# A change to a kernel

A Trainium2 kernel in Tile. Each change is traced through the code before it is run; then its result is given, and at the end why.

## The inputs

From the reference program:

~~~python
D_MODEL = 1024
BATCH = 1
SEQ = 256
DEPTH = 2
CHUNK = 64
N_A_LAYERS = DEPTH // 2
N_B_LAYERS = DEPTH - N_A_LAYERS
GMLP_BLOCK = 128
GMLP_WIDTH = D_MODEL
GMLP_GROUPS = 8
GMLP_GROUP_DIM = GMLP_WIDTH // GMLP_GROUPS
N_HEADS = 16
HEAD_DIM = D_MODEL // N_HEADS
LEFT_CHUNKS = 8
BAND = (LEFT_CHUNKS + 1) * CHUNK
PAD = LEFT_CHUNKS * CHUNK
REL_CLIP = 128
REL_SIZE = 2 * REL_CLIP + 1
D_FF = ((8 * D_MODEL // 3 + 127) // 128) * 128
CONV_WIDTH = 3
EPS = 1e-6
NEG_INF = -1e30
PLE_DIM = 256
SB_HEADS = 8
SB_HEAD_DIM = 64
SB_WIDTH = SB_HEADS * SB_HEAD_DIM
RW_HEADS = 8
RW_HEAD_DIM = 64
RW_WIDTH = RW_HEADS * RW_HEAD_DIM
RW_DECAY_LORA = 64
RW_AAA_LORA = 64
RW_GATE_LORA = 160
RW_GN_EPS = 64e-5
RW_IN = 3 * RW_WIDTH + RW_DECAY_LORA + RW_AAA_LORA + RW_GATE_LORA
HYB_IN = 3 * SB_WIDTH + RW_IN
HYB_OUT = SB_WIDTH + RW_WIDTH
MLA_HEADS = 16
MLA_NOPE = 64
MLA_ROPE = 32
MLA_V = 64
MLA_Q_RANK = 384
MLA_KV_RANK = 256
MLA_DOWN = MLA_Q_RANK + MLA_KV_RANK + MLA_ROPE
def setup_inputs(seed=0):
    out = dict(first_inputs(seed))
    for name, value in second_inputs(seed + 1).items():
        if name != "x":
            out[name + "_2"] = value
    return out
def setup_inputs(seed=0):
    import zlib
    import numpy as np
    out = dict(_drawn_inputs(seed))
    spreads = {}
    factors = {'a_v_norm_g': 5.007,
     'a_b_s': 7.592,
     'kv_norm_g': 8.0,
     'b_norm_g': 8.0,
     'f_conv_b': 5.26,
     'ffn_conv_b_2': 8.0,
     'ple_gate_norm_2': 5.866,
     'rw_a0_2': 4.227,
     'rw_k_k_2': 2.999,
     'rw_ln_w_2': 3.168,
     'rw_ln_b_2': 8.0,
     'mla_q_norm_2': 8.0,
     'mla_kv_norm_2': 5.198}
    for name, (base, spread) in spreads.items():
        noise = np.random.default_rng([zlib.crc32(name.encode()), seed]).standard_normal(out[name].shape)
        drawn = base * np.exp(spread * noise) if base else spread * noise
        out[name] = __import__('jax').numpy.asarray(drawn.astype(out[name].dtype))
    for name, factor in factors.items():
        out[name] = (out[name] * factor).astype(out[name].dtype)
    return out
~~~

## The kernel

This version passes the check below. Parts that the changes do not touch are left out, as marked.

~~~python
import math
from collections import deque
from contextlib import ExitStack, contextmanager
import numpy as np
import concourse.bass as bass
import concourse.tile as tile
from concourse import mybir
F32 = mybir.dt.float32
F32R = mybir.dt.float32r
I32 = mybir.dt.int32
AF = mybir.ActivationFunctionType
ALU = mybir.AluOpType
AX = mybir.AxisListType
E = mybir.EngineType
NOSYNC = mybir.DependencyInfo(mybir.DependencyClass.NoSync, mybir.DependencyReason.DATA)
PSUM = bass.MemoryType.PSUM
P = 128
S = 256
D = 1024
KD = D // P
FF = 2816
KF = FF // P
CT = 8
HT = 2
LOOK = 2
NEG = -1e30
# ... lines 27 to 49 left out
def _shape_consts():
# ... lines 51 to 55 left out
    diag = np.where(i[None, :] <= i[:, None], 0.0, NEG).astype(f)
# ... lines 57 to 75 left out
    km = np.zeros((P, P), f)
# ... lines 77 to 80 left out
    cols = np.zeros((P, 8), f)
    cols[:, 0] = inv[i % 16]
    for e, (c0, s0) in enumerate(((64, 96), (32, 0))):
        ph, a, one = np.zeros(P), np.zeros(P), np.ones(P)
        ph[c0:c0 + 32] = math.pi / 2
        a[c0:c0 + 32] = 1.0
        a[s0:s0 + 32] = sgn
        one[c0:c0 + 32] = 0.0
        one[s0:s0 + 32] = 0.0
        cols[:, 1 + 3 * e], cols[:, 2 + 3 * e], cols[:, 3 + 3 * e] = ph, a, one
    c["rope"] = cols
    return c
CONSTS = _shape_consts()
CGROUP = {
    "c0": ["ident", "ones", "hones"],
# ... lines 96 to 101 stand in the diff
class Sums:
    def __init__(self, net, tag="sqa"):
        self.net, self.tag, self.acc = net, tag, None
    def add(self, h, scale=1.0):
        net = self.net
        sq = net.t(net.sp, [P, S], self.tag if self.acc is None else "sq")
        net.nc.scalar.activation(sq, h, AF.Square, scale=scale)
        if self.acc is not None:
            a2 = net.t(net.sp, [P, S], self.tag)
            net.nc.vector.tensor_tensor(a2, self.acc, sq, ALU.add)
            sq = a2
        self.acc = sq
    def total(self, ps):
        for t in range(2):
            self.net.mm(ps[:, t:t + 1], self.acc[:, t * P:t * P + P], self.net.cst["ones"][:, 0:1])
    def mean(self, dim):
        net = self.net
        ps = net.pa([P, 2])
        self.total(ps)
        x = net.t(net.sp, [P, 2], "msq")
# ... lines 122 to 134 stand in the diff
        self.dg = self.net.diag(self.rT)
    def spread(self):
        self.rb = self.net.bcast(dg=self.dg)
    def pair(self):
        return self.rb.unsqueeze(1).to_broadcast([P, 2, S])
class Last:
    def __init__(self, net, p):
        self.net, self.p, self.sq, self.n = net, p, [], 0
        self.hg = net.t(p, [P, KD, S], "hg", bufs=1)
        self.ps = net.po([P, 2])
# ... lines 145 to 170 stand in the diff
            net.mm(ps, net.cst["ones"], dg[:, t])
            for k in range(2):
                o = net.t(self.p, [P, KD // 2, P], "out", bufs=4)
                ks = slice(k * KD // 2, (k + 1) * KD // 2)
                v.tensor_tensor(o, self.hg[:, ks, t * P:t * P + P], ps.unsqueeze(1).to_broadcast([P, KD // 2, P]), ALU.mult)
                (net.nc.sync, net.nc.scalar)[k].dma_start(out=out[:, ks, t], in_=o)
class Hidden:
    def __init__(self, net, p):
        self.net, self.p, self.H, self.pr = net, p, [], None
# ... lines 180 to 191 left out
    def last(self, x, y):
        self.product(x, y)
        self.high()
        self.low()
class Embed:
    def __init__(self, net, l, p):
        self.net, self.l, self.p = net, l, p
        pt = net.t(p, [P, 2, S], "ple_p", bufs=1)
        net.nc.sync.dma_start(out=pt, in_=net.d["p"][l])
        self.X = [net.split_plain(pt[:, k]) for k in range(2)]
        self.E, self.sums = [], Sums(net, "sqb")
    def step(self, i):
        net = self.net
# ... lines 205 to 223 left out
class Net:
# ... lines 225 to 233 left out
        self.raw = pool("raw", 4)
        self.whp = pool("whp", 3)
        self.wlp = pool("wlp", 3)
        self.sp = pool("sp", 2)
        self.xp = pool("xp", KD)
        self.side = 0
# ... lines 240 to 246 left out
        self.cst = {}
# ... lines 248 to 251 left out
    def t(self, pool, shape, tag, dt=F32, **k):
        return pool.tile(shape, dt, tag=tag, name=self.uid(tag), **k)
    def pg(self, shape=(P, 512)):
        return self.t(self.psg, list(shape), "g")
    def ps(self, shape):
        return self.t(self.pss, list(shape), "s")
    def pt(self, shape):
        return self.t(self.pst, list(shape), "t")
    def po(self, shape):
        return self.t(self.pso, list(shape), "o")
    def pa(self, shape=(P, 512)):
        self.turn ^= 1
        return (self.ps if self.turn else self.pt)(shape)
    def mm(self, out, lhsT, rhs, start=True, stop=True):
        self.nc.tensor.matmul(out, lhsT=lhsT, rhs=rhs, start=start, stop=stop, skip_group_check=True)
# ... lines 267 to 275 left out
    def col(self, name, idx=(0,), j=0):
        o = VOFF[name, idx] + j
        return self.vec[:, o:o + 1]
    def cols(self, name, idx=(0,), n=KD):
        o = VOFF[name, idx]
        return self.vec[:, o:o + n]
    def _chunk(self, c):
# ... lines 283 to 285 left out
        raw = self.t(self.raw, [P, CT * P], "raw")
# ... lines 287 to 289 left out
        parts = [slice(o, o + n) for o in range(0, CT * P, n)]
# ... lines 291 to 296 left out
    def after(self, ins):
        if self.fence is not None:
            self.tc.add_manual_dep(ins.ins, self.fence.ins.name, NOSYNC, reason="order")
    def w(self, name, idx, k0, cols, n=1):
        i = len(self.spec)
        c, o = divmod(i, CT)
        assert o + n <= CT
        for k in range(c, c + 1 + LOOK):
            self._chunk(k)
        for k in range(n):
            self.spec.append((name, idx, k0, cols(k) if callable(cols) else cols))
        hi, lo = self.chunks[c]
        return hi[:, o * P:(o + n) * P], lo[:, o * P:(o + n) * P]
    def gemm_tile(self, X, ps, name, idx, cols, first=True, k0=0, ks=None, n=None):
        n = n or len(X)
        for k in range(*(ks or (0, n))):
            xh, xl = X[k]
            wh, wl = self.w(name, idx, k0 + k * P, cols)
            self.mm(ps, wh, xh, start=first and k == 0, stop=False)
            self.mm(ps, wh, xl, start=False, stop=False)
            self.mm(ps, wl, xh, start=False, stop=k == n - 1)
    def gemm_pair(self, X, ps, name, idx, parts, late=False, mid=None):
        n = len(X)
        for ks in ((0, n - 1), (n - 1, n)) if late else ((0, n),):
            for j, cols in enumerate(parts):
                if mid and j:
                    mid()
# ... lines 324 to 334 stand in the diff
                self.mm(ps2[t], xl[:, ts], wh, start=False, stop=False)
                self.mm(ps2[t], xh[:, ts], wl, start=False, stop=k == n - 1)
    @contextmanager
    def phase(self, name, xbufs=1):
        self.side ^= 1
        with self.tc.tile_pool(name=name, bufs=2, side="right" if self.side else "left", reuse_waits="tile") as p:
            self.p, self.xbufs = p, xbufs
            yield p
    def xtile(self, own=True):
        if own:
            return [self.t(self.p, [P, S], n, F32R, bufs=self.xbufs) for n in ("xh", "xl")]
        return [self.t(self.xp, [P, S], n, F32R) for n in ("xh", "xl")]
    def split(self, h, gain, own=True):
        xh, xl = self.xtile(own)
        self.nc.scalar.activation(xh, h, AF.Copy, scale=gain)
        self.nc.vector.scalar_tensor_tensor(xl, h, gain, xh.bitcast(F32), ALU.mult, ALU.subtract)
        return xh, xl
    def enter(self, gains):
        n = Norm(self, gains)
        n.scale()
        n.spread()
        return n.X, n.rT, n.rb
    def split_plain(self, src, xh=None, xl=None):
        if xh is None:
            xh, xl = self.xtile()
# ... lines 360 to 362 left out
    def newton(self, x, n, out=None, alone=False):
        v, sp = self.nc.vector, self.sp
# ... lines 365 to 374 left out
        for k in range(3):
            v.scalar_tensor_tensor(a, y, -0.5, y, ALU.mult, ALU.mult)
            v.tensor_tensor(b, a, x, ALU.mult)
            last = v.scalar_tensor_tensor(ys[k], b, 1.5, y, ALU.add, ALU.mult)
# ... lines 379 to 382 left out
    def stats(self, tiles, dim):
        sums = Sums(self)
        for h in tiles:
            sums.add(h)
        rT = self.newton(sums.mean(dim), 2)
        return rT, self.bcast(rT)
    def diag(self, rT):
        dg = self.t(self.sp, [P, 2, P], "dg")
        for t in range(2):
            self.nc.vector.tensor_scalar(dg[:, t], self.cst["ident"], rT[:, t:t + 1], None, ALU.mult)
        return dg
    def bcast(self, rT=None, dg=None):
        dg = self.diag(rT) if dg is None else dg
        ps = self.pa([P, S])
        self.mm(ps, self.cst["ones"], dg.rearrange("p a b -> p (a b)"))
        rb = self.t(self.sp, [P, S], "rb", bufs=3)
        self.nc.scalar.copy(rb, ps)
        return rb
    def add_h(self, i, ps):
        self.nc.vector.tensor_tensor(self.h[i], ps, self.h[i], ALU.add)
    def proj_residual(self, X, name, idx, tiles=range(KD), late=False):
        if late:
            ps = self.pg([P, 2, S])
            self.gemm_pair(X, ps, name, idx, [((i * P, P),) for i in tiles[0:2]], late=True)
            for j in range(2):
                self.add_h(tiles[j], ps[:, j])
            tiles = tiles[2:]
        for i in tiles:
            ps = self.pg([P, S])
            self.gemm_tile(X, ps, name, idx, ((i * P, P),))
            self.add_h(i, ps)
# ... lines 414 to 426 left out
    def gmlp(self):
        nc, d = self.nc, self.d
        v, a = nc.vector, nc.scalar
        nm = Norm(self, self.cols("a_norm_g"), 2)
        X = nm.X
        with self.phase("gmlp", 8) as p, self.pe_order():
# ... lines 433 to 458 left out
            x2 = self.t(p, [P, 2], "vms2")
# ... lines 460 to 489 left out
            def gate(*groups):
                for g in groups:
                    s2 = self.t(p, [P, S], "gs2")
                    v.tensor_tensor(s2, M[g], U[g], ALU.mult)
                    G.append(self.split_plain(s2))
# ... lines 495 to 500 left out
            up(6, 1)
            gate(4, 5)
            mix(6)
# ... lines 504 to 574 stand in the diff
                r = slice(64 * e, 64 * e + 64)
                if b == 0:
                    self.mm(po[r], vh[e][0], wts[e][:, 0:256], stop=False)
# ... lines 578 to 584 stand in the diff
            tile = {}
            plan = {(0, 1): [lambda: self.tc.keep_in_program_order(self.nc.scalar.preload_act_table(func))], (0, 13): [nm.scale], (1, 11): [nm.spread]}
            def put(i, n, f, j):
                plan.setdefault((i, n), []).append(lambda: f(j, tile[j]))
# ... lines 589 to 591 left out
            for i in range(3, KF):
                for n, f in zip((0, 1, 9), stages):
                    put(i, n, f, i - 1)
            for i in range(KF):
                tile[i] = self.pg([P, 2, S])
                cols = [(((j * KF + i) * P, P),) for j in range(2)]
                for n, (j, k) in enumerate(steps if i else sorted(steps, key=lambda x: x[1] == KD - 1)):
                    for f in plan.get((i, n), ()):
# ... lines 600 to 615 stand in the diff
        nm = Norm(self, self.cols("f_norm_g", (l,)))
        with self.phase(f"ffn1_{l}") as p:
            pads = [self.t(p, [P, 2, S + 2], f"pad{i}", bufs=1) for i in range(3)]
            for t in pads:
                nc.gpsimd.memset(t[:, :, 0:2], 0.0)
            hid = Hidden(self, p)
            C = {}
            def scaled(i, ps):
                v.tensor_tensor(pads[i % 3][:, :, 2:], ps, nm.pair(), ALU.mult)
                if i > 1:
                    hid.product(*C.pop(i - 1))
            def conv(i, ps):
                if i == 1:
                    hid.product(*C.pop(0))
                cc, pad = [], pads[i % 3]
                cw = lambda k, j: self.col("f_conv_w", (l, k), j * KF + i)
                for j in (1, 0):
                    c0 = self.t(p, [P, S], "c0", bufs=3)
# ... lines 634 to 649 left out
    def between(self, step):
        v, sp, B = self.nc.vector, self.sp, self.btw
# ... lines 652 to 654 left out
            self.tc.keep_in_program_order(v.tensor_tensor(g, gf, self.cols("attn_norm_2", (0,)), ALU.mult))
# ... lines 656 to 661 left out
        if step == 1:
            ps = self.pa([P, 4])
            for k in range(2):
                B["sums"][k].total(ps[:, 2 * k:2 * k + 2])
            x = self.t(sp, [P, 4], "msq4", bufs=1)
            y = self.t(sp, [P, 2], "msq")
            v.tensor_scalar(x[:, 0:2], ps[:, 0:2], 1.0 / D, EPS, ALU.mult, ALU.add)
            v.tensor_scalar(y, x[:, 0:2], EPS, None, ALU.mult)
            v.scalar_tensor_tensor(x[:, 2:4], ps[:, 2:4], 1.0 / D, y, ALU.mult, ALU.add)
            B["r"] = self.newton(x, 4, alone=True)
            B["rT"] = B["r"][:, 2:4]
            B["dg"] = self.diag(B["rT"])
        if step == 2:
            B["rb"] = self.bcast(dg=B["dg"])
        if step == 3:
# ... lines 677 to 687 stand in the diff
            hid = Hidden(self, p)
            C = {}
            def scaled(i, ps):
                v.tensor_tensor(pads[i % 3][:, :, 2:], ps, nm.pair(), ALU.mult)
                if i > 1:
                    hid.product(C.pop(i - 1), pads[(i - 1) % 3][:, 0, 2:])
            def conv(i, ps):
                if i == 1:
                    hid.product(C.pop(0), pads[0][:, 0, 2:])
                pad = pads[i % 3]
                cw = lambda k: self.col("ffn_conv_w_2", (l, k), i)
                c0 = self.t(p, [P, S], "c0", bufs=3)
                a.activation(c0, pad[:, 1, 2:], AF.Identity, bias=self.col("ffn_conv_b_2", (l,), i), scale=cw(2))
                hid.high()
                c1 = self.t(p, [P, S], "c1", bufs=3)
                v.scalar_tensor_tensor(c1, pad[:, 1, 1:S + 1], cw(1), c0, ALU.mult, ALU.add)
                C[i] = self.t(p, [P, S], "c2", bufs=3)
                v.scalar_tensor_tensor(C[i], pad[:, 1, 0:S], cw(0), c1, ALU.mult, ALU.add)
            def act(i, ps):
                hid.low()
                ge = self.t(p, [P, S], "sg")
                a.activation(ge, C[i], AF.Gelu)
# ... lines 710 to 716 stand in the diff
                if last:
                    last.write()
# ... lines 719 to 725 stand in the diff
            return ps
        def gate(i, n, ps):
            z = self.t(p, [P, 2, S], "ple_z")[:, 0:n]
            v.tensor_tensor(z, ps, nm.pair()[:, 0:n], ALU.mult)
            th = self.t(p, [P, 2, S], "ple_t")[:, 0:n]
            a.activation(th, z, AF.Tanh, scale=0.5)
            ge = self.t(p, [P, 2, S], "ple_g")[:, 0:n]
            v.scalar_tensor_tensor(ge, th, 1.0, E[i // 2][:, i % 2:i % 2 + n], ALU.add, ALU.mult)
# ... lines 734 to 739 stand in the diff
        second = product(2, 2)
        nm.spread()
        gate(0, 2, first)
        gate(2, 2, second)
# ... lines 744 to 750 stand in the diff
        v, a, g = nc.vector, nc.scalar, nc.gpsimd
        self.between(0)
        with self.phase("hyb") as p:
            self.hybrid_body(p, self.btw["X"])
    def hybrid_body(self, p, X):
        nc, d, cst = self.nc, self.d, self.cst
        v, a, g = nc.vector, nc.scalar, nc.gpsimd
        self.load_consts(p, "c1")
        NTM, NST, NB2 = 10, 5, 18
        f1 = lambda dt=F32: self.t(p, [P, S], "f1", dt, bufs=20)
        tm = lambda *sh: self.t(p, list(sh) or [P, S], "tm", bufs=NTM)
        b2 = lambda *sh: self.t(p, [P, *sh], "b2", bufs=NB2)
        st = lambda: self.t(p, [P, 384], "st", bufs=NST)
# ... lines 764 to 777 left out
        pads = [one(f"rpad{i}", P, 2, S + 1) for i in range(2)]
# ... lines 779 to 784 left out
        E = one("E", P, 4, 4, 65)
# ... lines 786 to 795 left out
        R = dict(kx={}, rx={}, vx={}, gl={}, qa={}, kv={}, kr={}, vr={}, ENL={}, TA={}, KP={}, KR={}, BK={}, GR={}, GB={},
                 MA={}, Y={}, Y2={}, Z={}, W={}, G1={}, BG={}, bo={}, BV={}, BT={}, ST={}, YC={}, OB={}, out={}, ps={}, ps2={})
        cnt = [0]
        def mixed(step, *parts):
            n, key = len(parts), parts[0][0]
# ... lines 801 to 803 left out
                self.gemm_tile(X, R["ps"][key][:, step], "hyb_w_in_2", (0,), parts[step][1], first=step == 0)
# ... lines 805 to 807 left out
            v.tensor_tensor(pad[:, 0:n, 1:], R["ps"][key], self.btw["rb"].unsqueeze(1).to_broadcast([P, n, S]), ALU.mult)
# ... lines 809 to 958 left out
            v.tensor_tensor(R["W"][q], ps, bc8(f"lev{l}"), ALU.mult)
# ... lines 960 to 968 left out
        def val(j):
            ps = self.pa([P, 4, 2, 64])
            x = R["vx"][j]
            for c in range(4):
                cs = slice(c * 64, c * 64 + 64)
                self.mm(ps[64:128, c, 0], x[0:64, cs], cst["ident"][0:64, 0:64])
                self.mm(ps[0:64, c, 1], x[64:128, cs], cst["ident"][64:128, 64:128])
            a.copy(SV[64:128, j, :, 0], ps[64:128, :, 0])
            a.copy(SV[0:64, j, :, 1], ps[0:64, :, 1])
            ps = self.pa([P, S])
            self.mm(ps, cst["bones"], R["KP"][j])
            R["bo"][j] = f1()
            v.tensor_tensor(R["bo"][j], ps, x, ALU.mult)
# ... lines 982 to 1092 left out
            v.scalar_tensor_tensor(q, ps, 0.125, self.btw["rb"], ALU.mult, ALU.mult)
# ... lines 1094 to 1118 left out
        def sz(j, e):
# ... lines 1120 to 1122 left out
            th = st()
            a.activation(th, ps, AF.Tanh, scale=0.5)
            sg = th
            v.scalar_tensor_tensor(sg, th, 1.0, cst["sbmask"], ALU.add, ALU.mult)
            b = st()
# ... lines 1128 to 1130 left out
            v.tensor_tensor_scan(ex[:, 130:386], b[:, 128:384], b[:, 128:384], 1.0, ALU.mult, ALU.bypass)
            w = sg
            v.tensor_tensor(w[:, 0:128], sg[:, 0:128], ex[:, 0:128], ALU.mult)
            v.tensor_tensor(w[:, 128:384], sg[:, 128:384], ex[:, 129:385], ALU.mult)
# ... lines 1135 to 1143 stand in the diff
            X = dict(enumerate(OA)) if ks[1] == 4 else OA + [R["OB"][k] for k in range(4)]
            self.gemm_tile(X, R["out"][q][:, j], "hyb_w_out_2", (0,), (((2 * q + j) * P, P),), first=j == 0, ks=ks, n=KD)
        def pp(q, j):
            out(q, j, (0, 4))
# ... lines 1148 to 1158 stand in the diff
        for t in range(n):
            self.nc.tensor.transpose(ps[:, t * P:t * P + P], r[:, t * 8:t * 8 + 8], self.cst["ident"])
        o = self.t(p, [8, 2 * P], "rows", bufs=1)[:, 0:n * P]
        self.nc.scalar.copy(o, ps)
        return o
# ... lines 1164 to 1284 stand in the diff
            self.gmlp()
        if "f0" in stages:
            self.ffn1(0)
        if "att" in stages:
            self.attention_block1()
        if "f1" in stages:
# ... lines 1291 to 1300 stand in the diff
            for i in range(KD):
                self.nc.sync.dma_start(out=self.d["out"][:, i * S:i * S + S], in_=self.h[i])
def pack_weights(inputs, spec, nchunks):
    wall = np.zeros((nchunks, P, CT, P), np.float32)
    for i, (name, idx, k0, pieces) in enumerate(spec):
# ... lines 1306 to 1308 left out
        for j in idx:
            w = w[j]
        c, o = divmod(i, CT)
        at = 0
        for c0, n in pieces:
# ... lines 1314 to 1317 left out
def pack_inputs(inputs):
# ... lines 1319 to 1322 left out
    for name, idx, n in VECS:
# ... lines 1324 to 1336 left out
    dg = inputs["b_rel_bias"][0][:, np.clip(q - k, -128, 128) + 128]
    of = inputs["b_rel_bias"][0][:, np.clip(q + P - k, -128, 128) + 128]
# ... lines 1339 to 1347 left out
def build(nc, inputs, stages=None, nchunks=NCH):
# ... lines 1349 to 1370 left out
~~~

## The check

Each version is built for the chip and then run in the instruction-level simulator with its race detector on. The run must end, and the outputs must be finite and agree with the reference within bounds. A version can fail by a data race, a semaphore race, a deadlock, NaN or inf, wrong values, a read of memory that it has not written, or a refusal by the build. The simulator fills memory that was never written with NaN and refuses most reads of bytes that still belong to an earlier tile. Tile gives a tile its slot at its first write; tiles of one tag take their slots in the order in which the code first writes them, while other ready work may be reordered; a deadlock over slots is found when the kernel is built.

## Change 1, to the kernel above

~~~diff
--- before.py
+++ after.py
@@ -96,6 +96,21 @@
     "c1": ["sbmask", "anti", "bones", "sel", "reset", "gmask", "amask", "eye64", "lev4", "lev5"],
     "c2": ["causal", "kmap", "rope"],
 }
+ATT_ORDER = """
+val.0.0 val.0.1 val.0.2 val.0.3 val.0.4 val.0.5 val.0.6 val.0.7 val.1.0 ns val.1.1 val.1.2 val.1.3 val.1.4 val.1.5
+val.1.6 nb val.1.7 vev.0 vev.1 xq k.0 q.0 k.1 s.0.0 s.0.1 q.1 t.0.0 t.0.1 k.2 pv.0 s.1.0 s.1.1 t.1.0 q.2 t.1.1 pv.1
+s.2.0 s.2.1 k.3 t.2.0 q.3 t.2.1 pv.2 s.3.0 s.3.1 k.4 t.3.0 q.4 t.3.1 pv.3 s.4.0 s.4.1 k.5 t.4.0 q.5 t.4.1 pv.4 s.5.0
+s.5.1 k.6 t.5.0 q.6 t.5.1 pv.5 s.6.0 s.6.1 k.7 t.6.0 q.7 t.6.1 pv.6 s.7.0 s.7.1 oa.0 t.7.0 oa.1 t.7.1 pv.7 ob.0 ob.1
+oa.2 ob.2 oa.3 ob.3 oa.4 ob.4 oa.5 ob.5 oa.6 ob.6 oa.7 ob.7
+"""
+MLA_ORDER = """
+dn.0.0.0.7 dn.0.1.0.7 dn.0.0.7.8 dn.0.1.7.8 dn.1.0 ns dn.1.1.0.5 nb ev.0 xkv dn.1.1.5.8 ev.1 dn.2.0 dn.2.1 nkv val.0.0
+val.0.1 ev.2 xq vev.0 val.1.0 val.1.1 nq vev.1 kr bkv k.0 bq q.0.0 q.0.1 k.1 s.0.0 s.0.1 q.1.0 q.1.1 k.2 s.1.0 s.1.1
+t.0.0 t.0.1 q.2.0 pv.0 t.1.0 q.2.1 t.1.1 s.2.0 s.2.1 pv.1 k.3 q.3.0 q.3.1 t.2.0 t.2.1 k.4 s.3.0 pv.2 s.3.1 q.4.0 q.4.1
+t.3.0 t.3.1 pv.3 s.4.0 s.4.1 k.5 q.5.0 q.5.1 t.4.0 s.5.0 t.4.1 s.5.1 pv.4 k.6 q.6.0 q.6.1 t.5.0 s.6.0 t.5.1 pv.5 s.6.1
+k.7 q.7.0 q.7.1 oa.0 t.6.0 s.7.0 t.6.1 s.7.1 pv.6 t.7.0 oa.1 t.7.1 pv.7 ob.0 ob.1 oa.2 ob.2 oa.3 ob.3 oa.4 ob.4 oa.5
+ob.5 oa.6 ob.6 oa.7 ob.7
+"""
 HYB_ORDER = """
 kx.0.0 btw.1 kx.0.1 btw.2 kx.0.2 kx.1.0 kx.1.1 kx.1.2 wal.0 wal.1 wal.2 rx.0.0 rx.0.1 rx.0.2 kn.0 kn.1 kn.2 kn.3 rx.1.0 rx.1.1 rx.1.2 lora_.0 lora_.1 knf vx.0.0 vx.0.1 vx.0.2 lora_.2 lora_.3 prep.0 prep.1 vx.1.0 vx.1.1 vx.1.2 prep.2 gp.0 gl.0 gl.2 prep.3 gp.1 qa.0 am.0 gp.2 qa.1 gp.3 am.1 invl qa.2 val.0 val.1 bv.0 qa.3 val.2 val.3 bv.1 kv.0.0 kv.0.1 kv.0.2 invc kv.0.3 kv.0.4 kv.0.5 kv.0.6 kv.0.7 bt.0.0 bt.1.0 bt.0.1 bt.1.1 invs jk.0 kv.1.0 jk.1 kv.1.1 jk.2 jk.3 kv.1.2 lw_.4.0 sz.0.0 lw_.4.1 kv.1.3 ly.0 sz.0.1 ly.1 kv.1.4 lz.0 sz.1.0 lz.1 kv.1.5 lw_.5.0 sz.1.1 lw_.5.1 kv.1.6 lz.0 kv.1.7 lz.1 btw.3 gt.0 ck.0 jv.0 ct.0 jv.1 gt.1 cs_.0 gt.2 cy.0 ck.1 sp.0 ct.1 sz.2.0 cs_.1 sz.2.1 cy.1 ck.2 sp.1 ct.2 sz.3.0 cs_.2 gn.0 sz.3.1 cy.2 ck.3 gv.0 sp.2 ct.3 gvf.0 gt.3 sp.3 cy.3 ob.0.0 pp.0.0 gn.1 pp.0.1 gv.1 ob.1.0 pp.1.0 pp.1.1 pp.2.0 gvf.1 pp.2.1 ob.0.1 ob.1.1 pf.0.0 pf.0.1 pf.1.0 pf.1.1 pf.2.0 pf.2.1 pf.3.0.0 pf.3.1.0
 """
@@ -122,13 +137,13 @@
         net.nc.vector.tensor_scalar(x, ps, 1.0 / dim, EPS, ALU.mult, ALU.add)
         return x
 class Norm:
-    def __init__(self, net, gains, n=KD):
-        self.net, self.gains, self.sums, self.X = net, gains, Sums(net), []
+    def __init__(self, net, gains, n=KD, own=False):
+        self.net, self.gains, self.own, self.sums, self.X = net, gains, own, Sums(net), []
         self.take(0, n)
     def take(self, i0, i1):
         for i in range(i0, i1):
             h = self.net.h[i]
-            self.X.append(self.net.split(h, self.gains[:, i:i + 1], False))
+            self.X.append(self.net.split(h, self.gains[:, i:i + 1], self.own))
             self.sums.add(h)
     def scale(self):
         self.rT = self.net.newton(self.sums.mean(D), 2)
@@ -145,26 +160,31 @@
     def add(self, i, n):
         net = self.net
         h = net.hh[i // HT][:, i % HT:i % HT + n]
-        sq = net.t(self.p, [P, 2, S], "hsq")[:, 0:n]
+        sq = net.t(self.p, [P, 2, S], "hsq", bufs=3)[:, 0:n]
         net.nc.scalar.activation(sq, h, AF.Square)
         self.sq += [sq[:, j] for j in range(n)]
         for j in range(n):
             net.nc.scalar.activation(self.hg[:, i + j], h[:, j], AF.Copy, scale=net.col("final_norm_2", (), i + j))
-    def total(self):
+    def total(self, n):
         net = self.net
-        for x in self.sq:
+        for x in self.sq[self.n:n]:
             for t in range(2):
                 net.mm(self.ps[:, t:t + 1], x[:, t * P:t * P + P], net.cst["ones"][:, 0:1], start=self.n + t == 0,
                        stop=self.n == KD - 1)
             self.n += 1
-        self.sq = []
     def write(self):
         net = self.net
         v = net.nc.vector
-        self.total()
+        self.total(KD)
         x = net.t(net.sp, [P, 2], "msq")
         v.tensor_scalar(x, self.ps, 1.0 / D, EPS, ALU.mult, ALU.add)
-        dg = net.diag(net.newton(x, 2))
+        y, z, w, r = (net.t(net.sp, [P, 2], f"nwy2_{k}") for k in (0, 1, 2, 0))
+        net.nc.scalar.activation(y, x, AF.Sqrt)
+        v.reciprocal(z, y)
+        v.scalar_tensor_tensor(w, z, -0.5, z, ALU.mult, ALU.mult)
+        v.tensor_tensor(w, w, x, ALU.mult)
+        v.scalar_tensor_tensor(r, w, 1.5, z, ALU.add, ALU.mult)
+        dg = net.diag(r)
         out = net.d["out"].rearrange("p (i t s) -> p i t s", i=KD, t=2)
         for t in range(2):
             ps = net.pa([P, P])
@@ -324,11 +344,11 @@
                 self.gemm_tile(X, ps[:, j], name, idx, cols, first=j == 0, ks=ks)
     def pe_order(self):
         return self.tc.manual_schedule(engines={E.PE})
-    def gemm_rows(self, X, ps2, name, idx, c0, ks=None, n=None):
+    def gemm_rows(self, X, ps2, name, idx, c0, ks=None, n=None, cols=lambda c0, j: ((c0 + j * P, P),)):
         n = n or len(X)
         for k in range(*(ks or (0, n))):
             xh, xl = X[k]
-            wh, wl = self.w(name, idx, k * P, lambda j: ((c0 + j * P, P),), 4)
+            wh, wl = self.w(name, idx, k * P, lambda j: cols(c0, j), 4)
             for t in range(2):
                 ts = slice(t * P, t * P + P)
                 self.mm(ps2[t], xh[:, ts], wh, start=k == 0, stop=False)
@@ -504,71 +524,98 @@
             up(7, 1)
             gate(6, 7)
             self.proj_residual(G, "a_w_out", (0,), late=True)
+    def steps(self, order, env):
+        with self.pe_order():
+            for step in order.split():
+                name, *args = step.split(".")
+                env[name](*(int(x) for x in args))
+    def value_steps(self, p, X, name, idx, cols, scale):
+        vv = [self.t(p, [P, D], "vv") for _ in range(2)]
+        ps2 = {}
+        def val(hf, k):
+            if k == 0:
+                ps2[hf] = [(self.pa if hf else self.pg)() for _ in range(2)]
+            self.align(4)
+            self.gemm_rows(dict(enumerate(X)), ps2[hf], name, idx, hf, (k, k + 1), len(X), cols)
+        def vev(hf):
+            for t in range(2):
+                self.nc.scalar.activation(vv[t][:, hf * 512:hf * 512 + 512], ps2[hf][t], AF.Copy, scale=scale()[:, t:t + 1])
+        return vv, val, vev
+    def head_steps(self, p, parts, vv, name, idx):
+        nc = self.nc
+        v, a = nc.vector, nc.scalar
+        W, WT, O, out = {}, {}, [], {}
+        def s(i, e):
+            q, k, bias = parts(i, e)
+            ps = self.ps([P, 384])
+            self.mm(ps[:, 0:128], q[:, 0:P], k[:, 0:P])
+            self.mm(ps[:, 128:384], q[:, P:S], k)
+            s_ = self.t(p, [P, 384], "s", bufs=3)
+            m = self.t(p, [P, 2], "m", bufs=4)
+            x = self.t(p, [P, 384], "e", bufs=3)
+            l = self.t(p, [P, 2], "l", bufs=4)
+            blocks = (slice(0, 128), slice(128, 384))
+            for j, c in enumerate(blocks):
+                v.tensor_tensor_reduce(s_[:, c], ps[:, c], bias[:, c], -1.0, 3e38, ALU.add, ALU.min, m[:, j:j + 1])
+            for j, c in enumerate(blocks):
+                a.activation(x[:, c], s_[:, c], AF.Exp, bias=m[:, j:j + 1], scale=-1.0, accum_out=l[:, j:j + 1])
+            rl = self.t(p, [P, 2], "rl", bufs=4)
+            v.reciprocal(rl, l)
+            pn = self.t(p, [P, 384], "pn", bufs=4)
+            v.tensor_scalar(pn[:, 0:128], x[:, 0:128], rl[:, 0:1], None, ALU.mult)
+            a.activation(pn[:, 128:384], x[:, 128:384], AF.Copy, scale=rl[:, 1:2])
+            W[i, e] = pn
+        def t(i, e):
+            WT[i, e] = self.turned(p, W[i, e], (0, 1, 2), "wt", 4)
+        def pv(i):
+            self.pv_heads([WT[i, e] for e in range(2)],
+                          [[x[:, i * P + 64 * e:i * P + 64 * e + 64] for x in vv] for e in range(2)], O)
+        def oa(i):
+            out[i] = self.pg([P, S])
+            self.gemm_tile(dict(enumerate(O)), out[i], name, idx, ((i * P, P),), ks=(0, KD - 2), n=KD)
+        def ob(i):
+            self.gemm_tile(O, out[i], name, idx, ((i * P, P),), ks=(KD - 2, KD))
+            self.add_h(i, out[i])
+        return dict(s=s, t=t, pv=pv, oa=oa, ob=ob)
     def attention_block1(self):
         nc, d = self.nc, self.d
         v, a = nc.vector, nc.scalar
-        Xk, rT, rb = self.enter(self.cols("kv_norm_g", ()))
+        nm = Norm(self, self.cols("kv_norm_g", ()))
         with self.phase("att1", 16) as p:
-            vv = [self.t(p, [P, D], "vv") for _ in range(2)]
-            for hf in range(2):
-                ps2 = [self.pg() for _ in range(2)]
-                self.gemm_rows(Xk, ps2, "w_kv", (), D + hf * 512)
-                for t in range(2):
-                    a.activation(vv[t][:, hf * 512:hf * 512 + 512], ps2[t], AF.Copy, scale=rT[:, t:t + 1])
-            bg = self.cols("b_norm_g")
-            Xq = [self.split(h, bg[:, i:i + 1]) for i, h in enumerate(self.h)]
-            O = []
-            bias = None
-            for i in range(KD):
+            vv, val, vev = self.value_steps(p, nm.X, "w_kv", (), lambda hf, j: ((D + hf * 512 + j * P, P),), lambda: nm.rT)
+            Xq, K, Q, B = [], {}, {}, {}
+            def xq():
+                bg = self.cols("b_norm_g")
+                for i, h in enumerate(self.h):
+                    Xq.append(self.split(h, bg[:, i:i + 1]))
+            def k(i):
                 ps = self.pg([P, S])
-                self.gemm_tile(Xk, ps, "w_kv", (), ((i * P, P),))
-                k = self.t(p, [P, S], "k", bufs=3)
-                v.tensor_tensor(k, ps, rb, ALU.mult)
+                self.gemm_tile(nm.X, ps, "w_kv", (), ((i * P, P),))
+                K[i] = self.t(p, [P, S], "k", bufs=3)
+                v.tensor_tensor(K[i], ps, nm.rb, ALU.mult)
+            def q(i):
                 ps = self.pg([P, S])
                 self.gemm_tile(Xq, ps, "b_w_q", (0,), ((i * P, P),))
-                q = self.t(p, [P, S], "q", bufs=3)
-                v.scalar_tensor_tensor(q, ps, 0.125, rb, ALU.mult, ALU.mult)
+                Q[i] = self.t(p, [P, S], "q", bufs=3)
+                v.scalar_tensor_tensor(Q[i], ps, 0.125, nm.rb, ALU.mult, ALU.mult)
                 if i % 2 == 0:
-                    bias = self.t(p, [P, 4, 384], "bias")
-                    nc.gpsimd.dma_start(out=bias, in_=d["bias"][i // 2])
-                    for s in (0, 256):
-                        nc.gpsimd.memset(bias[0:64, :, s + 64:s + 128], NEG)
-                W = [self.softmax_head(p, q[r], k[r], bias[:, 2 * (i % 2) + e])
-                     for e, r in enumerate((slice(0, 64), slice(64, 128)))]
-                self.pv_heads(p, W, [[x[:, i * P + 64 * e:i * P + 64 * e + 64] for x in vv] for e in range(2)],
-                              O, (0, 1, 2), "wt", 4)
-            self.proj_residual(O, "b_w_o", (0,))
-    def softmax_head(self, p, q, k, bias):
-        nc = self.nc
-        v, a = nc.vector, nc.scalar
-        ps = self.ps([P, 384])
-        self.mm(ps[:, 0:128], q[:, 0:P], k[:, 0:P])
-        self.mm(ps[:, 128:384], q[:, P:S], k)
-        s = self.t(p, [P, 384], "s", bufs=3)
-        m = self.t(p, [P, 2], "m", bufs=4)
-        e = self.t(p, [P, 384], "e", bufs=3)
-        l = self.t(p, [P, 2], "l", bufs=4)
-        parts = (slice(0, 128), slice(128, 384))
-        for i, c in enumerate(parts):
-            v.tensor_tensor_reduce(s[:, c], ps[:, c], bias[:, c], -1.0, 3e38, ALU.add, ALU.min, m[:, i:i + 1])
-        for i, c in enumerate(parts):
-            a.activation(e[:, c], s[:, c], AF.Exp, bias=m[:, i:i + 1], scale=-1.0, accum_out=l[:, i:i + 1])
-        rl = self.t(p, [P, 2], "rl", bufs=4)
-        v.reciprocal(rl, l)
-        pn = self.t(p, [P, 384], "pn", bufs=4)
-        v.tensor_scalar(pn[:, 0:128], e[:, 0:128], rl[:, 0:1], None, ALU.mult)
-        a.activation(pn[:, 128:384], e[:, 128:384], AF.Copy, scale=rl[:, 1:2])
-        return pn
-    def pv_heads(self, p, W, vh, O, order, tag, bufs, out=(None, None)):
-        nc = self.nc
-        wts = []
-        for w in W:
-            pt = self.pt([P, 384])
-            for b, s in enumerate(order):
-                nc.tensor.transpose(pt[:, b * P:b * P + P], w[:, s * P:s * P + P], self.cst["ident"])
-            wt = self.t(p, [P, 384], tag, bufs=bufs)
-            nc.scalar.copy(wt, pt)
-            wts.append(wt)
+                    B[i] = B[i + 1] = self.t(p, [P, 4, 384], "bias")
+                    nc.gpsimd.dma_start(out=B[i], in_=d["bias"][i // 2])
+                    for c in (0, 256):
+                        nc.gpsimd.memset(B[i][0:64, :, c + 64:c + 128], NEG)
+            def parts(i, e):
+                r = slice(64 * e, 64 * e + 64)
+                return Q[i][r], K[i][r], B[i][:, 2 * (i % 2) + e]
+            env = dict(val=val, vev=vev, xq=xq, k=k, q=q, ns=nm.scale, nb=nm.spread)
+            self.steps(ATT_ORDER, env | self.head_steps(p, parts, vv, "b_w_o", (0,)))
+    def turned(self, p, w, order, tag, bufs):
+        pt = self.pt([P, 384])
+        for b, s in enumerate(order):
+            self.nc.tensor.transpose(pt[:, b * P:b * P + P], w[:, s * P:s * P + P], self.cst["ident"])
+        wt = self.t(p, [P, 384], tag, bufs=bufs)
+        self.nc.scalar.copy(wt, pt)
+        return wt
+    def pv_heads(self, wts, vh, O, out=(None, None)):
         po = self.po([P, S])
         for b in range(2):
             for e in range(2):
@@ -578,7 +625,7 @@
                 else:
                     self.mm(po[r, P:S], vh[e][1], wts[e][:, 256:384], start=False)
         O.append(self.split_plain(po, *out))
-    def gated_layer(self, nm, hid, name, l, down, stages, last, func, engines, extra=lambda i: None):
+    def gated_layer(self, nm, hid, name, l, down, stages, last, func, engines, extra=lambda i: None, late=lambda: None):
         scaled, conv, act = stages
         steps = [(j, k) for j in range(2) for k in range(KD)]
         with self.tc.manual_schedule(engines=engines):
@@ -600,16 +647,18 @@
                         f()
                     self.gemm_tile(nm.X, tile[i][:, j], name, (l,), cols[j], first=j == 0, ks=(k, k + 1))
                 extra(i)
-            ps = self.pg([P, S])
-            for k in range(KF):
-                if k < 3:
-                    stages[k](KF - 1, tile[KF - 1])
-                elif k == 3:
+            ps = self.pg([P, 2, S])
+            for n, (j, k) in enumerate(sorted(((j, k) for j in range(2) for k in range(KF)), key=lambda x: x[1] >= KF - 2)):
+                if n < 3:
+                    stages[n](KF - 1, tile[KF - 1])
+                elif n == 3:
                     last()
-                self.gemm_tile(hid.H, ps, *down, ((0, P),), ks=(k, k + 1), n=KF)
+                self.gemm_tile(hid.H, ps[:, j], *down, ((j * P, P),), first=j == 0, ks=(k, k + 1), n=KF)
+        late()
         with self.pe_order():
-            self.add_h(0, ps)
-            self.proj_residual(hid.H, *down, range(1, KD))
+            for j in range(2):
+                self.add_h(j, ps[:, j])
+            self.proj_residual(hid.H, *down, range(2, KD))
     def ffn1(self, l):
         nc = self.nc
         v, a = nc.vector, nc.scalar
@@ -677,11 +726,11 @@
             rb1 = self.bcast(B["r"][:, 0:2])
             for i in range(KD):
                 v.scalar_tensor_tensor(self.h[i], self.h[i], gf[:, i:i + 1], rb1, ALU.mult, ALU.mult)
-    def ffn2(self, l):
+    def ffn2(self, l, late=lambda p: None):
         nc = self.nc
         v, a = nc.vector, nc.scalar
         nm = Norm(self, self.cols("ffn_norm_2", (l,)))
-        with self.phase(f"ffn2_{l}", 2) as p:
+        with self.phase(f"ffn2_{l}", KD) as p:
             pads = [self.t(p, [P, 2, S + 2], f"pad{i}", bufs=1) for i in range(3)]
             for t in pads:
                 nc.gpsimd.memset(t[:, 1, 0:2], 0.0)
@@ -710,7 +759,7 @@
                 C[i] = ge
             emb = Embed(self, l, p)
             self.gated_layer(nm, hid, "ffn_w_in_2", l, ("ffn_w_out_2", (l,)), (scaled, conv, act),
-                             lambda: hid.last(C.pop(KF - 1), pads[(KF - 1) % 3][:, 0, 2:]), AF.Gelu, {E.PE}, emb.step)
+                             lambda: hid.last(C.pop(KF - 1), pads[(KF - 1) % 3][:, 0, 2:]), AF.Gelu, {E.PE}, emb.step, lambda: late(p))
             with self.pe_order():
                 last = Last(self, p) if l else None
                 self.ple(l, emb.E, p, last)
@@ -719,7 +768,7 @@
     def ple(self, l, E, p, last=None):
         nc = self.nc
         v, a = nc.vector, nc.scalar
-        nm = Norm(self, self.cols("ple_gate_norm_2", (l,)))
+        nm = Norm(self, self.cols("ple_gate_norm_2", (l,)), own=True)
         def product(i, n):
             ps = self.pg([P, n, S])
             self.gemm_pair(nm.X, ps, "ple_w_gate_2", (l,), [(((i + j) * P, P),) for j in range(n)], late=i == 0)
@@ -734,6 +783,8 @@
             h = self.hh[i // HT][:, i % HT:i % HT + n]
             v.tensor_tensor(h, h, ge, ALU.add)
             if last:
+                if i == KD - 1:
+                    self.tc.keep_in_program_order(a.preload_act_table(AF.Sqrt))
                 last.add(i, n)
         first = product(0, 2)
         nm.scale()
@@ -744,7 +795,7 @@
         for i, n in ((4, 2), (6, 1), (7, 1)):
             ps = product(i, n)
             if last:
-                last.total()
+                last.total(i - 2)
             gate(i, n, ps)
     def hybrid(self):
         nc, d, cst = self.nc, self.d, self.cst
@@ -1135,9 +1186,9 @@
             R["ST"][j, e] = w
         OA = []
         def sp(j):
-            self.pv_heads(p, [R["ST"][j, e] for e in range(2)],
+            self.pv_heads([self.turned(p, R["ST"][j, e], (0, 2, 1), "st", NST) for e in range(2)],
                           [[R["vr"][t][:, j * P + 64 * e:j * P + 64 * e + 64] for t in (1, 0)] for e in range(2)],
-                          OA, (0, 2, 1), "st", NST, (f1(F32R), f1(F32R)))
+                          OA, (f1(F32R), f1(F32R)))
         def out(q, j, ks):
             if (j, ks[0]) == (0, 0):
                 R["out"][q] = self.pg([P, 2, S])
@@ -1148,11 +1199,7 @@
         def pf(q, j, k0=4):
             out(q, j, (k0, KD))
             self.add_h(2 * q + j, R["out"][q][:, j])
-        env = dict(locals())
-        with self.pe_order():
-            for step in HYB_ORDER.split():
-                name, *args = step.split(".")
-                env[name](*(int(x) for x in args))
+        self.steps(HYB_ORDER, dict(locals()))
     def rows(self, p, r):
         n = r.shape[1] // 8
         ps = self.pa([8, n * P])
@@ -1164,121 +1211,121 @@
     def align(self, n):
         while len(self.spec) % n:
             self.w(None, None, 0, ())
-    def mla(self):
-        X, rT, rb = self.enter(self.cols("attn_norm_2", (1,)))
-        with self.phase("mla", 13) as p:
-            self.mla_body(p, X, rb)
-    def mla_body(self, p, X, rb):
+    def rope_tables(self, p, tmp):
         nc, d, cst = self.nc, self.d, self.cst
-        v, a, g = nc.vector, nc.scalar, nc.gpsimd
+        v, a = nc.vector, nc.scalar
         self.load_consts(p, "c2")
-        pi = self.t(p, [P, S], "pos", I32, bufs=1)
-        a.dma_start(out=pi, in_=d["pos"].partition_broadcast(P))
-        pf = self.t(p, [P, S], "posf", bufs=1)
+        new = lambda tag, dt=F32: self.t(tmp, [P, S], tag, dt)
+        pi = new("ra", I32)
+        nc.sync.dma_start(out=pi, in_=d["pos"].partition_broadcast(P))
+        pf = new("rb_")
         v.tensor_copy(pf, pi)
         rc = cst["rope"]
-        ang = self.t(p, [P, S], "ang", bufs=1)
+        ang = new("rc")
         v.tensor_scalar(ang, pf, rc[:, 0:1], None, ALU.mult)
-        kf = self.t(p, [P, S], "kf", bufs=1)
+        kf = new("rb_")
         v.tensor_scalar(kf, ang, 1.0 / (2 * math.pi), None, ALU.mult)
-        ki = self.t(p, [P, S], "ki", I32, bufs=1)
+        ki = new("ra", I32)
         v.tensor_copy(ki, kf)
-        kf2 = self.t(p, [P, S], "kf2", bufs=1)
+        kf2 = new("rd")
         v.tensor_copy(kf2, ki)
         C1 = 6.28125
         C2 = 0.0019350051879882812
         C3 = 2 * math.pi - C1 - C2
         r0 = ang
-        for ci, cc in enumerate((C1, C2, C3)):
-            r1 = self.t(p, [P, S], f"red{ci}", bufs=1)
+        for cc in (C1, C2, C3):
+            r1 = new("rc")
             v.scalar_tensor_tensor(r1, kf2, -cc, r0, ALU.mult, ALU.add)
             r0 = r1
-        tabs = []
+        self.tabs = []
         for e in range(2):
-            x = self.t(p, [P, S], "rx0")
+            x = new("ra")
             v.tensor_scalar(x, r0, rc[:, 1 + 3 * e:2 + 3 * e], None, ALU.add)
             for cmp, sg in ((ALU.is_gt, -1.0), (ALU.is_lt, 1.0)):
-                m = self.t(p, [P, S], "rxm")
+                m = new("rb_")
                 v.tensor_scalar(m, x, -sg * math.pi, sg * 2 * math.pi, cmp, ALU.mult)
-                x2 = self.t(p, [P, S], "rx1")
+                x2 = new("ra")
                 v.tensor_tensor(x2, x, m, ALU.add)
                 x = x2
-            y = self.t(p, [P, S], "rx2")
+            y = new("rb_")
             v.tensor_scalar(y, x, 3.1415925, -3.1415925, ALU.min, ALU.max)
-            s = self.t(p, [P, S], "rx3")
+            s = new("rd")
             a.activation(s, y, AF.Sin)
             t = self.t(p, [P, S], f"tab{e}", bufs=1)
             v.tensor_scalar(t, s, rc[:, 2 + 3 * e:3 + 3 * e], rc[:, 3 + 3 * e:4 + 3 * e], ALU.mult, ALU.add)
-            tabs.append(t)
+            self.tabs.append(t)
+    def mla(self):
+        nm = Norm(self, self.cols("attn_norm_2", (1,)))
+        with self.phase("mla", 13) as p:
+            self.mla_body(p, nm)
+    def mla_body(self, p, nm):
+        nc, cst, tabs = self.nc, self.cst, self.tabs
+        v, a = nc.vector, nc.scalar
         swap = lambda c: ((c + 16, 16), (c, 16))
-        def down(tag, *parts):
-            ps = self.pg([P, 2, S])
-            for i, pieces in enumerate(parts):
-                self.gemm_tile(X, ps[:, i], "mla_w_down_2", (0,), pieces, first=i == 0)
-            c = self.t(p, [P, 2, S], tag, bufs=1)
-            v.tensor_tensor(c, ps, rb.unsqueeze(1).to_broadcast([P, 2, S]), ALU.mult)
-            return c[:, 0], c[:, 1]
-        def latent(c, gain):
-            gs = self.cols(gain, n=len(c))
-            out = [self.split(x, gs[:, i:i + 1]) for i, x in enumerate(c)]
-            rT, rb = self.stats(c, P * len(c))
-            return out, rT, rb
-        ckv = down("ckv", *(((384 + j * P, P),) for j in range(2)))
-        cq = down("cq", *(((j * P, P),) for j in range(2)))
-        cq2, kro = down("ckr", ((2 * P, P),), swap(640) + ((640, 32), (-1, 64)))
-        Xkv, rkT, rkb = latent(ckv, "mla_kv_norm_2")
-        Xq, rqT, rqb = latent((*cq, cq2), "mla_q_norm_2")
-        km = self.t(p, [64, S], "km", bufs=1)
-        v.tensor_tensor(km, kro[0:64], tabs[1][0:64], ALU.mult)
-        psk = self.pa([P, S])
-        self.mm(psk, cst["kmap"][0:64], km)
-        krot = self.t(p, [P, S], "krot", bufs=1)
-        a.copy(krot, psk)
-        tq = []
-        for e in range(2):
-            t = self.t(p, [P, S], f"tq{e}", bufs=1)
-            v.scalar_tensor_tensor(t, tabs[e], 1.0 / math.sqrt(96.0), rqb, ALU.mult, ALU.mult)
-            tq.append(t)
-        vv = [self.t(p, [P, D], "vv") for _ in range(2)]
-        self.align(4)
-        for hf in range(2):
-            ps2 = [self.pg() for _ in range(2)]
-            n = len(Xkv)
-            for k, (xh, xl) in enumerate(Xkv):
-                wh, wl = self.w("mla_w_ukv_2", (0,), k * P,
-                                lambda j: tuple(((8 * hf + 2 * j + u) * P + 64, 64) for u in range(2)), 4)
-                for t in range(2):
-                    ts = slice(t * P, t * P + P)
-                    self.mm(ps2[t], xh[:, ts], wh, start=k == 0, stop=False)
-                    self.mm(ps2[t], xl[:, ts], wh, start=False, stop=False)
-                    self.mm(ps2[t], xh[:, ts], wl, start=False, stop=k == n - 1)
-            for t in range(2):
-                a.activation(vv[t][:, hf * 512:hf * 512 + 512], ps2[t], AF.Copy, scale=rkT[:, t:t + 1])
-        O = []
-        for i in range(KD):
+        R = {}
+        DOWN = [[((384 + j * P, P),) for j in range(2)], [((j * P, P),) for j in range(2)],
+                [swap(640) + ((640, 32), (-1, 64)), ((2 * P, P),)]]
+        Xkv, Xq, Q = [], [], {}
+        def dn(q, j, k0=0, k1=KD):
+            if (j, k0) == (0, 0):
+                R["dn", q] = self.pg([P, 2, S])
+            self.gemm_tile(nm.X, R["dn", q][:, j], "mla_w_down_2", (0,), DOWN[q][j], first=j == 0, ks=(k0, k1))
+        def ev(q):
+            c = self.t(p, [P, 2, S], f"c{q}", bufs=1)
+            v.tensor_tensor(c, R["dn", q], nm.pair(), ALU.mult)
+            R["c", q] = [c[:, 0], c[:, 1]]
+        def parts(c, gain, X):
+            gs, sums = self.cols(gain, n=len(c)), Sums(self)
+            for i, x in enumerate(c):
+                X.append(self.split(x, gs[:, i:i + 1]))
+                sums.add(x)
+            return sums
+        def xkv():
+            R["skv"] = parts(R["c", 0], "mla_kv_norm_2", Xkv)
+        def xq():
+            R["sq"] = parts([*R["c", 1], R["c", 2][1]], "mla_q_norm_2", Xq)
+            R["km"] = self.t(p, [64, S], "km", bufs=1)
+            v.tensor_tensor(R["km"], R["c", 2][0][0:64], tabs[1][0:64], ALU.mult)
+        def nkv():
+            R["rkT"] = self.newton(R["skv"].mean(256), 2)
+            R["dkv"] = self.diag(R["rkT"])
+        def nq():
+            R["dq"] = self.diag(self.newton(R["sq"].mean(384), 2))
+        def bkv():
+            R["rkb"] = self.bcast(dg=R["dkv"])
+        def bq():
+            rqb = self.bcast(dg=R["dq"])
+            R["tq"] = [self.t(p, [P, S], f"tq{e}", bufs=1) for e in range(2)]
+            for e in range(2):
+                v.scalar_tensor_tensor(R["tq"][e], tabs[e], 1.0 / math.sqrt(96.0), rqb, ALU.mult, ALU.mult)
+        ks = [[self.t(p, [P, S], "kh", bufs=6) for _ in range(3)] for _ in range(2)]
+        def kr():
+            psk = self.po([P, S])
+            self.mm(psk, cst["kmap"][0:64], R["km"])
+            for k in range(3):
+                for e in range(2):
+                    r2 = slice(64 - 64 * e, 128 - 64 * e)
+                    a.copy(ks[e][k][r2], psk[r2])
+        def k(i):
             ps = self.pg([P, S])
             self.gemm_tile(Xkv, ps, "mla_w_ukv_2", (0,), ((2 * i * P, 64), ((2 * i + 1) * P, 64)))
-            kh = []
             for e in range(2):
                 r = slice(64 * e, 64 * e + 64)
-                r2 = slice(64 - 64 * e, 128 - 64 * e)
-                k = self.t(p, [P, S], "kh", bufs=4)
-                v.tensor_tensor(k[r], ps[r], rkb[r], ALU.mult)
-                g.tensor_copy(k[r2], krot[r2])
-                kh.append(k)
-            W = []
-            for e in range(2):
-                h = 2 * i + e
-                ps = self.pg([P, S])
-                n0, r0_ = ((h * 96, 64),), ((h * 96 + 64, 32),)
-                sw = swap(h * 96 + 64)
-                self.gemm_tile(Xq, ps, "mla_w_uq_2", (0,), n0 + r0_ + sw if e == 0 else sw + r0_ + n0)
-                q = self.t(p, [P, S], "qh", bufs=4)
-                v.tensor_tensor(q, ps, tq[e], ALU.mult)
-                W.append(self.softmax_head(p, q, kh[e], cst["causal"]))
-            self.pv_heads(p, W, [[x[:, i * P + 64 * e:i * P + 64 * e + 64] for x in vv] for e in range(2)],
-                          O, (0, 1, 2), "wt", 4)
-        self.proj_residual(O, "mla_w_o_2", (0,))
+                v.tensor_tensor(ks[e][i % 3][r], ps[r], R["rkb"][r], ALU.mult)
+        def q(i, e):
+            h = 2 * i + e
+            ps = self.pg([P, S])
+            n0, r0, sw = ((h * 96, 64),), ((h * 96 + 64, 32),), swap(h * 96 + 64)
+            self.gemm_tile(Xq, ps, "mla_w_uq_2", (0,), n0 + r0 + sw if e == 0 else sw + r0 + n0)
+            Q[i, e] = self.t(p, [P, S], "qh", bufs=4)
+            v.tensor_tensor(Q[i, e], ps, R["tq"][e], ALU.mult)
+        vv, val, vev = self.value_steps(
+            p, Xkv, "mla_w_ukv_2", (0,),
+            lambda hf, j: tuple(((8 * hf + 2 * j + u) * P + 64, 64) for u in range(2)), lambda: R["rkT"])
+        env = dict(dn=dn, ev=ev, xkv=xkv, xq=xq, nkv=nkv, nq=nq, bkv=bkv, bq=bq, kr=kr, k=k, q=q, val=val, vev=vev,
+                   ns=nm.scale, nb=nm.spread)
+        heads = self.head_steps(p, lambda i, e: (Q[i, e], ks[e][i % 3], cst["causal"]), vv, "mla_w_o_2", (0,))
+        self.steps(MLA_ORDER, env | heads)
     def run(self, stages=("gmlp", "f0", "att", "f1", "hyb", "g0", "mla", "g1")):
         self.begin()
         if "gmlp" in stages:
@@ -1291,10 +1338,16 @@
             self.ffn1(1)
         if "hyb" in stages:
             self.hybrid()
+        rope = ExitStack()
+        if "mla" in stages:
+            rp = rope.enter_context(self.tc.tile_pool(name="rope", bufs=1, side="right" if self.side else "left"))
         if "g0" in stages:
-            self.ffn2(0)
+            self.ffn2(0, lambda p: self.rope_tables(rp, p) if "mla" in stages else None)
         if "mla" in stages:
+            if "g0" not in stages:
+                self.rope_tables(rp, rp)
             self.mla()
+        rope.close()
         if "g1" in stages:
             self.ffn2(1)
         if "raw" in stages:
~~~

### Trace

1. Hunks in order.
- Two order strings, `ATT_ORDER` and `MLA_ORDER`, for PE under `manual_schedule`.
- `Norm` gains `own`: X tiles come from phase pool `p` (tags xh/xl, `xbufs`) instead of `xp`.
- `Last`: "hsq" bufs 3, `total(n)` consumes a prefix, final rsqrt by Sqrt, reciprocal and one Newton step, tags `nwy2_0..2`.
- `gemm_rows` takes a `cols` function.
- New `steps`, `value_steps`, `head_steps`, `turned`; `attention_block1` becomes steps; PSUM tags g, s, t, o.
- `gated_layer`: the first down product covers two tiles in one `[P, 2, S]` bank; `late()` hook.
- `ffn2`: xbufs 2 to 8; `ple` uses `own=True`, preloads Sqrt, `last.total(i - 2)`.
- Hybrid `sp` uses `turned`.
- `rope_tables` split off with tags ra, rb_, rc, rd; `mla_body` becomes steps; "kh" is six fixed tiles; new pool "rope".

2. `Last.total`. Calls: i=4 gives `sq[0:2]`, i=6 `sq[2:4]`, i=7 `sq[4:5]`, `write` gives `sq[5:8]`. The slice is formed before the loop, so `self.n` runs 0..7 once. `start` only at n=0, t=0; column 1 finds its bit cleared and overwrites. "hsq" tiles: A(0,1), B(2,3), C(4,5), D(6), E(7), three slots. D needs A, freed by `total(2)`; E needs B, freed by `total(4)`; both precede on PE. C, D, E are live at `write`: three of three.

3. `Last.write`. `y` and `r` share `nwy2_0` in `sp` (bufs 2): both fit. The step is z(1.5 − 0.5·x·z²), correct for z≈x^-0.5. The Trainium skill, "ScalarE: Activation LUTs", warns that sqrt has a loose budget of 65536 ULP, about 0.8 %, with 58 ULP measured; one Newton step squares the error, to about 1e-4 at the budget's extreme. `v.tensor_tensor(w, w, x)` is in place with full overlap. Operands are SBUF.

4. Down product in `gated_layer`. Sorted order: j0 k0..19, j1 k0..19, j0 k20,21, j1 k20,21. With `first=j == 0`, `start` fires only at (0,0). The Trainium skill, "PSUM — Partial Sum Buffer", says this clears the bits of the whole bank, so j1 k0 overwrites, and the late j0 matmuls still find their bits set. 2×256 fp32 is one bank. `hid.last` runs at n=3 and completes 22 entries before `X[20]` is indexed at n=40. Tiles 0, 1 are added, `range(2, KD)` does the rest.

5. `ple` with `own=True`. Tag xh in the ffn2 pool has 8 slots. `Embed` takes two through `split_plain(pt[:, k])`; Norm needs all eight at once, so those two must be free. Their readers are in `Embed.step`, called as `extra(i)` before `ple`; its body is left out. Pool growth: xh/xl 4 to 16 KiB, rope temporaries 4 tags × 2 × 1 KiB = 8 KiB, hsq +2 KiB, against ffn1-sized pools; the total cannot be formed from the printed lines.

6. Rope tags, two slots each. ra: pi, ki, x, x2, x2, then x, x2, x2. The first x2 reads x and takes ki's slot, freed by `kf2`; the second takes x's slot, whose readers (m, first x2) are done. rc: ang, r1a, r1b (ang's slot, read by kf and r1a), r1c (r1a's slot); r1c stays live for both e and no later rc tile exists. rb_: pf, kf, m, m, y: each predecessor two back is finished. rd: kf2, s, s; kf2 is released after r1c. No cycle. Constants and `tab0/1` sit in `rp`, open until `rope.close()` after `mla`. `rp` opens on the side of the closed hybrid phase, ffn2_0 takes the other side, mla opens above `rp` and closes before it: nested order holds. Sync DMA of int32 to int32 has no cast.

7. Attention values. `cols(hf, j)` receives `c0 = hf` and yields D + hf·512 + j·128, the old columns. `align(4)` before each call satisfies `o + n <= CT`. hf=0 takes two g banks at val.0.0. val.1.0 takes `pa()` twice: one s, one t, held until vev.1. Then `ns` calls `pa` in `mean` and `nb` calls `pa` in `bcast`, one of each tag, while those are held; vev.1 needs `rT` from `ns`. This needs at least two slots in each of pss and pst. Pool sizes are left out. Eight banks over four pools, with `ps2 = [self.pg() ...]` and `late` use needing g≥2, permit 3/2/2/1; the printed lines do not show a cycle. `nm.rT` is read lazily at vev, after `ns`; `nm.rb` at k.0, after `nb`.

8. Attention slots. xh in att1: 8 Xq + 8 O = 16 = xbufs. K, bufs 3: k.3 needs K0, freed at s.0.1, earlier; k.7 follows s.4. Q likewise: q.3 after s.0. "bias", bufs 2: q.4 needs B0, last read s.1.1, earlier; q.6 needs B2, last read s.3.1, earlier. pn and wt (4): each is consumed within one head pair. oa.0 stands after pv.6, so O has 7 entries and `ks=(0, 6)` reads 0..5; `n=KD` keeps `stop` off. ob runs after pv.7 with `n=len(O)=8`, k=6,7, `start` false. oa.0, oa.1 hold two g banks; oa.2 follows ob.0.

9. MLA down. dn.0 order is j0 k0..6, j1 k0..6, j0 k7, j1 k7; one start, same argument as step 4. dn.1 opens while dn.0 is held until ev.0, which needs `nb`; `ns`, `nb` use `pa`. dn.2 follows ev.0. val.0.0 wants two g banks while dn.2 is unevacuated: with three slots they are the two that ev.0 and ev.1 free. No cycle. DOWN[2] now puts rope at j=0; `R["c", 2][1]` feeds Xq and `[0][0:64]` feeds km, consistent. val.1 holds s and t; `nq` takes one more `pa`; vev.1 follows and needs only `rkT` from `nkv`. `mean(256)`, `mean(384)` match P·len(c). "dg" (2): nm's is freed at `nb`, dkv and dq fit. "rb" (3): nm.rb, rkb, rqb. xh: 2+3+8 = 13.

10. `kr` and "kh". For e=0, r2 = 64:128, r = 0:64; e=1 reversed. ScalarE reads PSUM and writes SBUF on equal partitions; the removed GpSimd copy takes no needed wait with it, since Tile tracks the dependency. Six tiles, six slots, all halves written before s.0.0. Reuse `i % 3`: k.3 overwrites slot 0 after s.0.1 in program order; s.3.0 follows k.3 and precedes k.6; k.4 follows s.1.1; k.5 follows s.2.1; k.6 follows s.3.1; k.7 follows s.4.1. No head reads another's keys. "qh" (4): q.2.0 follows s.0.0; q.7.0 follows s.5.0. s.1.0 opens a third score with pn holding 4 until t.0.0: four slots suffice. oa.0 follows pv.5, so O has 6 entries, exactly indices 0..5.

11. PSUM collisions: Tile serialises same-bank pairs of engines; each e has its own score tile. Hybrid `sp` does the same transposes in the same order with tag "st".

12. No fault follows from the printed lines. Possible ones, by order met: SBUF space in ffn2 or mla (step 5), a slot deadlock if pss or pst had one slot (step 7). The riskiest new access is the rewrite of `ks[e][i % 3][r]`, closed by `k.3` standing after `s.0.1` and likewise down the string. The forecast is a pass.

Verdict before the run: it passes the check (chance of passing: 70 in 100).

### Result

The version passed the check.

## Why change 1 passed

A near version deadlocked:

~~~text
DeadlockException: Deadlock detected!
Tile xh2627_12890 (needed by I-12892, InstActivation from kernel.py::369) is waiting for a slot of tag 'xh' of pool 'ffn2_0' (bufs=2); all of that tag's slots are held by xh2620_12876, xh2623_12882.
Tile whi2656_12970 (needed by I-12973, InstActivation from kernel.py::314) is waiting for a slot of tag 'whi' of pool 'whp' (bufs=3); all of that tag's slots are held by whi2615_12813, whi2618_12843, whi2653_12940.
Tile raw2687_13135 (needed by I-13138, InstDMACopy from kernel.py::312) is waiting for a slot of tag 'raw' of pool 'raw' (bufs=4); all of that tag's slots are held by raw2655_12969, raw2669_13026, raw2672_13056, raw2684_13105.
[cut]
~~~

From that version to this one (the hunks that bear on the fault; 3 others are left out):

~~~diff
--- before.py
+++ after.py
@@ -730,5 +731,5 @@
         v, a = nc.vector, nc.scalar
         nm = Norm(self, self.cols("ffn_norm_2", (l,)))
-        with self.phase(f"ffn2_{l}", 2) as p:
+        with self.phase(f"ffn2_{l}", KD) as p:
             pads = [self.t(p, [P, 2, S + 2], f"pad{i}", bufs=1) for i in range(3)]
             for t in pads:
~~~

The place most exposed was `Norm(self, self.cols("ple_gate_norm_2", (l,)), own=True)` in `ple`. With `own`, `xtile` draws "xh" and "xl" from the phase pool with `bufs=self.xbufs`, not from `xp`, whose `pool("xp", KD)` gave eight slots in the passing kernel. `product(0, 2)` runs `gemm_pair` over all eight `nm.X`, and the later products read them again, so all eight "xh" tiles must be live together. The line that keeps it right is `with self.phase(f"ffn2_{l}", KD) as p`: eight slots for eight tiles.

The near version had `own=True` but still `self.phase(f"ffn2_{l}", 2)`. Its message names that shortage: xh2627_12890, needed by I-12892, waits for a slot of tag 'xh' of pool 'ffn2_0' (bufs=2), held by xh2620_12876 and xh2623_12882. These two are likely the first two `nm.X` tiles. They are released only after the later products, which stand behind the matmuls that need the third tile in PE order. The 'whi' and 'raw' waits likely follow from PE standing still.

The deciding rule comes from the code and the message: a tag needs as many slots as it has tiles live at once. The two `Embed` tiles share the tag; the passing run shows that they are released in time. The pass is a simulator result; the chip is not run.

The trace in hindsight. Step 5 decided it: "Tag xh in the ffn2 pool has 8 slots", and Norm needs all eight together.

Step 6 holds on the pool sides: `phase` flips `self.side` each time, so `rp` and mla share the side of the closed hybrid phase and ffn2_0 takes the other. Step 10 is false in "all halves written before s.0.0": `kr` writes the `r2` halves of all six "kh" tiles by then, but `k.2` stands after `s.0.1`, so the `r` halves of `ks[e][2]` are written later. They are first read at `s.2.0`, after `k.2`, so no fault follows.

Steps 5 (`Embed.step`, SBUF total), 7 and 9 (PSUM pool sizes, "3/2/2/1" a guess) and 4 (the body of `Hidden`) rested on left-out lines. The result settles both open doubts of step 12: SBUF space suffices, and pss and pst have enough slots.

To carry over. When a change moves tiles from one pool to another by a flag such as `own=True`, count how many tiles of that tag stay live together because later matmul chains read them again, and compare with the `bufs` that the new pool gives the tag.
